# A change to a kernel

A Trainium2 kernel in raw Bass. Each change is traced through the code before it is run; then its result is given, and at the end why.

## The inputs

From the reference program:

~~~python
D_MODEL = 1024
BATCH = 1
SEQ = 256
DEPTH = 2
DEC_BATCH = 1
DEC_SEQ = 256
PAST_LEN = 128
PLE_DIM = 256
N_MIXERS = 2
N_MLA_LAYERS = (DEPTH + 1) // 2
N_GDN_LAYERS = DEPTH // 2
MLA_HEADS = 8
MLA_NOPE_DIM = 128
MLA_ROPE_DIM = 64
MLA_V_DIM = 128
MLA_Q_LORA = 256
MLA_KV_LORA = 128
MLA_IN_DIM = MLA_Q_LORA + MLA_KV_LORA + MLA_ROPE_DIM
ROPE_THETA = 10000.0
Q_BLOCK = 128
GDN_HEADS = 8
GDN_DK = 128
GDN_DV = 128
GDN_CONV = 5
GDN_CHUNK = 64
GDN_QKV_DIM = 2 * GDN_HEADS * GDN_DK + GDN_HEADS * GDN_DV
GDN_IN_DIM = GDN_QKV_DIM + GDN_HEADS * GDN_DV + 4 * GDN_HEADS
N_EXPERTS = 16
D_EXPERT = 1024
EC_CAPACITY_FACTOR = 2
NORM_EPS = 1e-6
kernel_name = 'hybrid_mla_gdn_ec_encoder'
~~~

The reference program's inputs, by name, type and shape:

~~~text
x_prompt: float32 [1, 256, 1024]
x_sample: float32 [1, 256, 1024]
p_prompt: float32 [2, 1, 256, 256]
p_sample: float32 [2, 1, 256, 256]
norm_mix_g: float32 [2, 1024]
norm_ffn_g: float32 [2, 1024]
norm_ple_g: float32 [2, 1024]
final_norm_g: float32 [1024]
mla_w_in: float32 [1, 1024, 448]
mla_q_norm_g: float32 [1, 256]
mla_w_qb: float32 [1, 256, 1536]
mla_kv_norm_g: float32 [1, 128]
mla_w_kvb: float32 [1, 128, 2048]
mla_w_out: float32 [1, 1024, 1024]
gdn_w_in: float32 [1, 1024, 4128]
gdn_conv_w: float32 [1, 5, 3072]
gdn_A_log: float32 [1, 2, 8]
gdn_dt_bias: float32 [1, 2, 8]
gdn_norm_g: float32 [1, 128]
gdn_w_out: float32 [1, 1024, 1024]
moe_w_router: float32 [2, 1024, 16]
moe_w_gate: float32 [2, 16, 1024, 1024]
moe_w_up: float32 [2, 16, 1024, 1024]
moe_w_down: float32 [2, 16, 1024, 1024]
ple_w_proj: float32 [2, 256, 1024]
ple_w_gate: float32 [2, 1024, 1024]
~~~

## The kernel

This version passes the check below. Parts that the changes do not touch are left out, as marked.

~~~python
from contextlib import ExitStack
import numpy as np
import concourse.bass as bass
from concourse import mybir
P = 128
F32 = mybir.dt.float32
U32 = mybir.dt.uint32
ALU = mybir.AluOpType
ACT = mybir.ActivationFunctionType
AX_X = mybir.AxisListType.X
D = 1024
KD = D // P
NS = 2
SEQ = 256
T = NS * SEQ
NJ = T // P
NT = SEQ // P
# ... lines 18 to 21 left out
LAT = QL + KVL + ROPE
SCALE = (NOPE + ROPE) ** -0.5
PLE = 256
NE = 16
FE = 1024
CAP = 2 * SEQ // NE
NSLOT = 8
SLOTW = 4096
HALF = 512
GRP = 4
NQ = NE // GRP
# ... lines 33 to 39 stand in the diff
ROW_MIX, ROW_FFN, ROW_PLE, ROW_QN, ROW_KVN = 0, 16, 32, 48, 50
ROW_GDN = 51
NROWS = 52
GH = 8
CONV = 5
GQKV = 3 * D
# ... lines 46 to 55 left out
class Stage:
    def __init__(self, sem, name, n, readers, before=None):
        self.name, self.n, self.readers = name, n, readers
        self.filled = before.filled if before else sem(name + "_in_psum")
        self.read = before.read if before else {r: sem(f"{name}_read_{r}") for r in dict.fromkeys(readers)}
# ... lines 61 to 71 left out
        before = [x for x in range(i % len(self.readers)) if self.readers[x] == r]
# ... lines 73 to 97 left out
def trunk_kernel(nc, x_prompt, x_sample, p_prompt, p_sample, norm_mix_g, norm_ffn_g, norm_ple_g,
# ... lines 99 to 102 left out
    with ExitStack() as ctx:
        def sb(name, shape, dt=F32):
            return ctx.enter_context(nc.sbuf_tensor(name, shape, dt))
        def sem(name):
            return ctx.enter_context(nc.semaphore(name))
# ... lines 108 to 110 left out
        xn = sb("xn", [P, NJ, D])
        xt = sb("xt", [P, KD, T])
        work = sb("work", [P, D])
        ident = sb("ident", [P, P])
        ones = sb("ones", [P, P])
        diag32 = sb("diag32", [P, 32])
        gains = sb("gains", [P, 64])
        ffn_gains = sb("ffn_gains", [P, 4, 4])
        ss = sb("ss", [P, 32])
        rs = sb("rs", [P, 32])
# ... lines 121 to 126 stand in the diff
        cs = sb("cs", [P, 2, NT, ROPE // 2])
        wr = sb("wr", [P, KD, 2, NE])
        tri = sb("tri", [P, 4, P])
        hid_t = sb("hid_t", [P, 2, 4, P])
        blocks = sb("blocks", [P, 2 * LEVELS, 32], mybir.dt.uint8)
        conv_w = sb("conv_w", [P, CONV * 24])
# ... lines 133 to 136 left out
        psum = ctx.enter_context(nc.psum_tensor("banks", [P, NBANK, HALF], F32))
        def slot(n, k, w):
            return ring[:, n, 0:k * w].rearrange("p (k w) -> p k w", k=k)
# ... lines 140 to 155 left out
        qrr = xt[:, 4:8, :].rearrange("p k t -> p (k t)").rearrange("p (j w) -> p j w", j=NJ)
        ot = xt[:, :, :]
        flat_x = xn[:, :, :].rearrange("p j d -> p (j d)")
        mo_t1, mo_t2 = (flat_x[:, 2048 * a:2048 * a + 2048].rearrange("p (k w) -> p k w", k=4) for a in range(2))
        mo_s1, mo_s2 = (misc[:, 1024 * a:1024 * a + 1024].rearrange("p (k t) -> p k t", k=4) for a in range(2))
        mo_p1, mo_q, mo_w = (misc[:, o:o + 1024].rearrange("p (t w) -> p t w", t=NT) for o in (2816, 3840, 4864))
# ... lines 162 to 168 stand in the diff
        sg, hid = work[:, 0:HALF], work[:, HALF:D]
        aff = fac[:, 0, :, :].rearrange("p j e -> p (j e)").rearrange("p (n s e) -> p n s e", n=NT, s=NS)
# ... lines 171 to 174 left out
        soft = work[:, 640:704].rearrange("p (j e) -> p j e", j=NJ)
        topv = sb("topv", [32, CAP])
# ... lines 177 to 183 stand in the diff
            return ring[:, ple_slot(l, 0), 2048:3072].rearrange("p (j w) -> p j w", j=NJ)
        def ptt(l):
# ... lines 186 to 237 left out
        def stage(name, n, readers, add=True, before=None):
# ... lines 239 to 314 left out
        def piece(kind, n, kh):
            if kind == "down":
                return (6 * n + 8 if n < NE - 1 else NPIECE - 2) + kh
            first = 6 * n - 2 if n else 0
            return first + (2 if kind == "up" else 0) + kh
# ... lines 320 to 328 stand in the diff
        def last_user(r):
            return max(x for x in range(NPIECE) if slot_of(0, x) == place(0, r))
        def nth_load(l, m):
            return sum(slot_of(l, x) == slot_of(l, m) for x in range(m + 1))
        def ple_slot(l, n):
            return place(l, 2 + n)
        PER_LAYER = {"p_t_in_psum": 2, "p_t_read": 2, "pp_in_psum": 8, "pp_read": 8,
                     "gather_in_psum": 4 * NQ, "gather_read_act": 2 * NQ, "gather_read_dve": 2 * NQ,
# ... lines 337 to 342 stand in the diff
        for l in range(2):
# ... lines 344 to 393 left out
            L.s_pg = stage("ple_gate", 14, ["act"] * 2 + ["dve"] * 12, before=L.s_pxt)
# ... lines 395 to 407 stand in the diff
        soft_e, soft_n = sem("router_exp"), sem("router_softmax")
        top_done, onehot_done, gcol_in, gcol_done = sem("top_done"), sem("onehot_done"), sem("gcol_in_psum"), sem("gcol_done")
        gdn_in, alog_in = sem("w_ba_in"), sem("alog_in")
        conv_done, silu_q, sq16 = (sem(x) for x in ("conv_done", "qkv_silu", "head_squares"))
        sums_done, kfac_done, lb_done = sem("sums_done"), sem("k_factors"), sem("beta_log")
        ba_exp, ba_dve, fac_done = sem("ba_exp"), sem("ba_dve"), sem("factors")
        w_comb_done, x_comb_dve, x_comb_pool = sem("weight_sums"), sem("token_sums_dve"), sem("token_sums_pool")
        gm_done, atm_done, m32_done, mc_done, u1_init, t1_done, uf_done, t64_done, zeroed = (
            sem(x) for x in ("gm_done", "masked_decay", "m_blocks_done", "m_compact_done", "u_init", "t_level_done",
                             "u_spread_done", "t64_done", "core_zeroed"))
        mo_weights, mo_tokens, mo_pool, mo_added = (sem(x) for x in ("out_weight_sums", "out_token_sums", "out_added_pool", "out_added"))
        o_sq, o_sum, o_sqrt, gated = sem("o_squares"), sem("o_sums"), sem("o_sqrt"), sem("gated")
        gdn_out1_in = sem("gdn_out1_in")
        fg_in = sem("fg_in")
# ... lines 422 to 428 stand in the diff
        for n, key in enumerate(["w_lat", "w_qb", "w_kvb", "w_mo0", "w_mo1"]):
            take(key, n)
# ... lines 431 to 437 stand in the diff
            use[f"ple_p{l}"] = (loaded[ple_slot(l, 0)], 16 * count[ple_slot(l, 0)])
# ... lines 439 to 442 left out
        expert_w = {"gate": moe_w_gate, "up": moe_w_up, "down": moe_w_down}
# ... lines 444 to 447 left out
        norm_no = {n: i for i, n in enumerate(norms)}
        @block.sync
        def _(sp):
            for j in range(NJ):
                x = (x_prompt, x_sample)[j // NT]
                sp.dma_start(h[:, j, :], x[0, (j % NT) * P:(j % NT + 1) * P, :]).then_inc(x_in[j], 16)
            wl = mla_w_in[0].rearrange("(k p) n -> p k n", p=P)
            sp.dma_start(w_lat[:, 0:4, :], wl[:, 0:4, :]).then_inc(lat_in, 16)
            sp.dma_start(w_lat[:, 4:8, :], wl[:, 4:8, :]).then_inc(loaded[0], 16)
            sp.dma_start(w_qb, mla_w_qb[0].rearrange("(k p) n -> p k n", p=P)).then_inc(loaded[1], 16)
            sp.dma_start(w_kvb, mla_w_kvb[0]).then_inc(loaded[2], 16)
            wo = mla_w_out[0].rearrange("(k p) n -> p k n", p=P)
            for f in range(2):
                sp.dma_start(w_mo[f], wo[:, :, f * HALF:(f + 1) * HALF]).then_inc(loaded[3 + f], 16)
            def load_piece(l, m):
                if m < 4:
                    kind, n = ("gate", "up")[m // 2], 0
                elif m >= NPIECE - 2:
                    kind, n = "down", NE - 1
                else:
                    n = (m - 4) // 6 + 1
                    kind = ("gate", "up", "down")[(m - 4) % 6 // 2]
                    n -= kind == "down"
                kh = m % 2
                slot_n = slot_of(l, m)
# ... lines 473 to 483 stand in the diff
                if l == 1:
                    sp.wait_ge(moe_sem["w_used"], NPIECE)
                    wi = gdn_w_in[0].rearrange("(k p) n -> p k n", p=P)
                    sp.dma_start(wba[:, :, :], wi[:, :, 4 * D:4 * D + 32]).then_inc(gdn_in, 16)
                    for u in range(8):
                        if u >= 2:
                            v = u - 2
                            sp.wait_ge(*(s_qkv.full(part_no(v, P4) + 1) if v < 6 else s_z.full(4 * (v - 5))))
                        sp.dma_start(slot(6 + u % 2, KD, HALF), wi[:, :, u * HALF:(u + 1) * HALF]).then_inc(loaded[6 + u % 2], 16)
                    wo = gdn_w_out[0].rearrange("(k p) n -> p k n", p=P)
                    sp.wait_ge(*core["d"].full(16))
                    sp.dma_start(gw_out[1], wo[:, :, HALF:D]).then_inc(gdn_out1_in, 16)
                    sp.wait_ge(*core["z6"].full(QS))
                    sp.dma_start(gw_out[0], wo[:, :, 0:HALF]).then_inc(loaded[2], 16)
# ... lines 498 to 501 left out
                else:
# ... lines 503 to 519 stand in the diff
                        for s, x in enumerate((p_prompt, p_sample)):
                            sp.dma_start(pin(l)[:, NT * s:NT * s + NT, :],
                                         x[l, 0].rearrange("(j p) d -> p j d", p=P)).then_inc(loaded[n], 16)
                    sp.wait_ge(moe_sem["w_used"], user_before(m) + 1 + L.done["w_used"])
                    load_piece(l, m)
                wg = ple_w_gate[l].rearrange("(k p) n -> p k n", p=P)
                for f in range(2):
                    sp.wait_ge(moe_sem["w_used"], last_user(4 + f) + 1 + L.done["w_used"])
                    n = ple_slot(l, 2 + f)
                    sp.dma_start(slot(n, KD, HALF), wg[:, :, f * HALF:(f + 1) * HALF]).then_inc(loaded[n], 16)
                if l == 1:
                    sp.wait_ge(moe_sem["scat_in_psum"], 8 * NQ + L.done["scat_in_psum"])
                    sp.dma_start(fg, final_norm_g.partition_broadcast(P)).then_inc(fg_in, 16)
            for j in range(NJ):
                y = (y_prompt, y_sample)[j // NT]
                sp.wait_ge(out_ready, j + 1)
                sp.dma_start(y[0, (j % NT) * P:(j % NT + 1) * P, :], xn[:, j, :]).then_inc(out_done, 16)
            sp.wait_ge(out_done, 16 * NJ)
        @block.gpsimd
        def _(pool):
# ... lines 540 to 546 left out
            link(pool.affine_select(out=ident[:, :], in_=ident[:, :], compare_op=ALU.not_equal, fill=1.0,
                                    base=0, pattern=[[-1, P]], channel_multiplier=1))
            pool.sem_inc(ident_done, 1)
            link(pool.memset(diag32[:, :], 0.0))
            for g in range(4):
                link(pool.affine_select(out=diag32[:, :], in_=diag32[:, :], compare_op=ALU.not_equal, fill=1.0,
                                        base=-32 * g, pattern=[[-1, 32]], channel_multiplier=1))
# ... lines 554 to 693 left out
        def added(eng, name, j, f):
            i = norm_no[name]
            prev = norms[i - 1] if i else None
            if prev is None:
                eng.wait_ge(x_in[j], 16)
# ... lines 699 to 705 left out
            elif prev in ("ffn0", "ffn1"):
                eng.wait_ge(moe_sem["scat_free"], 8 * NQ * int(prev[3]) + 8 * (NQ - 1) + 2 * j + f + 1)
            else:
                eng.wait_ge(ple_added, 2 * NJ * int(prev[3]) + PLE_ORDER.index((j, f)) + 1)
        def norm_quarters(act, name, sigmoid):
            n = 4 * NJ * norm_no[name]
            def square(j, f):
                added(act, name, j, f)
                act.activation(work[:, f * HALF:(f + 1) * HALF], h[:, j, f * HALF:(f + 1) * HALF], ACT.Square, scale=1.0 / 32,
                               accum_out=half_ss[:, 2 * j + f:2 * j + f + 1]).then_inc(sq_done, 1)
            def with_eps(j, f, count):
                square(j, f)
                act.wait_ge(sq_done, n + count - 1)
                s = half_ss[:, 2 * j + f:2 * j + f + 1]
# ... lines 720 to 726 stand in the diff
                    act.wait_ge(rstd_done, NJ * norm_no[name] + j + 1)
                    dst, src = half(j, 0, name)
                    act.activation(dst, src, ACT.Copy, scale=rstd[:, j:j + 1]).then_inc(xn_act, 1)
# ... lines 730 to 755 left out
        def norm_act(act, name, j):
            i = norm_no[name]
            f_last = 0 if name in ("ffn0", "mix1", "last") and j >= NT else 1
            for f in (1 - f_last, f_last):
                added(act, name, j, f)
                junk = xn[:, j, f * HALF:(f + 1) * HALF] if name[:3] == "ple" else work[:, f * HALF:(f + 1) * HALF]
                s = half_ss[:, 2 * j + f:2 * j + f + 1]
                act.activation(junk, h[:, j, f * HALF:(f + 1) * HALF], ACT.Square, scale=1.0 / 32, accum_out=s).then_inc(sq_done, 1)
                if f != f_last and name[:3] != "ple":
# ... lines 765 to 771 stand in the diff
                act.activation(dst, src, ACT.Copy, scale=rstd[:, j:j + 1]).then_inc(xn_act, 1)
        def normed(name, j):
            return NJ * (norm_no[name] - 1) + j + 1
# ... lines 775 to 779 left out
        def xt_out(eng, which, st, row, from_=None):
# ... lines 781 to 791 left out
        def _(act):
# ... lines 793 to 815 left out
            for j in range(NJ):
                act.wait_ge(*s_lat.full(j + 1))
                row = psum[:, banks.bank(s_lat, j), 0:LAT]
# ... lines 819 to 836 left out
            for i in range(18):
                if i < 16:
# ... lines 839 to 842 left out
                    for qh in range(2):
                        ins = act.activation(prob[:, i % 2, qh * SEQ:(qh + 1) * SEQ],
                                             psum[:, b, qh * SEQ:(qh + 1) * SEQ], ACT.Exp,
                                             bias=rs[:, 16 + 2 * (i % 2) + qh:17 + 2 * (i % 2) + qh], scale=SCALE,
# ... lines 847 to 1068 left out
            for l in LAYERS:
# ... lines 1070 to 1088 left out
                def gather_out(q):
                    for kp in (0, 2):
                        act.wait_ge(moe_sem["gather_in_psum"], 4 * q + kp + 1 + L.done["gather_in_psum"])
                        for k in (2 * kp, 2 * kp + 1):
                            src = psum[:, 6, (k % 2) * 256:(k % 2 + 1) * 256].rearrange("p (s e c) -> p s e c", s=NS, e=GRP)
                            dst = xg[:, q % 2, k, :, :].rearrange("p e (s c) -> p s e c", s=NS)
                            ins = act.activation(dst, src, ACT.Copy, scale=ffn_gain(8 * l + k))
                        ins.then_inc(moe_sem["gather_read_act"], 1)
                def project_out(part):
                    for i in range(4 * part, 4 * part + 4):
# ... lines 1099 to 1104 stand in the diff
                        act.wait_ge(moe_sem["w_used"], piece("gate", ex, 1) + 1 + L.done["w_used"])
                        if ex:
# ... lines 1107 to 1115 stand in the diff
                            project_out(1)
# ... lines 1117 to 1123 stand in the diff
                        if ex == PPE + 1:
                            project_out(0)
                    elif ex % GRP == 2:
                        gather_out(ex // GRP + 1)
# ... lines 1128 to 1138 left out
        def _(pe):
            def turn_xn(st, name, late=None):
                def turn(k, j):
                    if k % 4 == 0:
                        pe.wait_ge(xn_dve if k >= 4 else xn_act, normed(name, j))
# ... lines 1144 to 1326 left out
            def gdn_pe():
# ... lines 1328 to 1341 left out
                for u in range(6):
# ... lines 1343 to 1354 left out
                    if u == 0:
                        pe.wait_ge(ba_dve, 3)
                        banks.claim(pe, s_cum, 0)
                        for a, masks_ in enumerate(((TRI_LE, TRI_GE), (TRI_GT, TRI_LT))):
                            for d in range(2):
                                c0 = 32 * (2 * a + d)
# ... lines 1361 to 1422 left out
                def build_kk(q, a):
                    d, s, n, j = lane(q, a)
                    i, c0, tok = 4 * q + a, GH + 4 * (q // 2), slice(j * P, (j + 1) * P)
# ... lines 1426 to 1430 left out
                def build_qk(q, a):
                    d, s, n, j = lane(q, a)
                    c0, tok = 4 * (q // 2), slice(j * P, (j + 1) * P)
                    four(build_banks, "qk", 4 * q + a, lambda g: qkv[:, GH + c0 + g, tok], lambda g: qkv[:, c0 + g, tok])
                def level_z(q, v):
# ... lines 1436 to 1440 left out
                    for u in range(16):
                        r0, c0 = 32 * (u % 4), P * (u // 4)
# ... lines 1443 to 1517 left out
                def with_state(name, q, a):
                    d, s, n, j = lane(q, a)
                    i, c0 = 4 * (q // 2) + a, (GH if name == "ks" else 0) + 4 * (q // 2)
# ... lines 1521 to 1659 left out
            for l in LAYERS:
# ... lines 1661 to 1685 left out
                def turn_onehot(q):
                    if q == 0:
                        pe.wait_ge(gcol_done, l + 1)
                    elif q == 1:
                        pe.wait_ge(moe_sem["gather_read_dve"], 4 + L.done["gather_read_dve"])
# ... lines 1691 to 1697 stand in the diff
                    for q in range(NQ):
# ... lines 1699 to 1705 stand in the diff
                    for kp in kps:
                        if q and kp < 2:
                            if q >= 2:
                                pe.wait_ge(moe_sem["scat_free"], 8 * (q - 1) + L.done["scat_free"])
# ... lines 1710 to 1715 left out
                        for k in range(2):
                            for s in range(NS):
# ... lines 1718 to 1745 stand in the diff
                    pe.wait_ge(moe_sem["hid_done"], n + 1 + L.done["hid_done"])
                    if n:
                        pe.wait_ge(moe_sem["hid_t_done"], n + L.done["hid_t_done"])
                    for ft in range(4):
                        mm = pe.transpose(psum[:, 4, ft * P:(ft + 1) * P], hid[:, ft * P:(ft + 1) * P], ident[:, :])
                    mm.then_inc(moe_sem["hid_t_in_psum"], 1)
                def scatter(q):
                    if q == 0:
                        L.s_st.wait_read(pe, 3)
                    if q == NQ - 1:
                        pe.wait_ge(moe_sem["hid_done"], NE + L.done["hid_done"])
                    pe.wait_ge(moe_sem["y_read_act"], GRP * (q + 1) + L.done["y_read_act"])
                    pe.wait_ge(moe_sem["y_read_dve"], GRP * (q + 1) + L.done["y_read_dve"])
                    for g in range(8):
                        j, f = g // 2, g % 2
                        if q == NQ - 1 and g >= 2:
                            if g >= 6:
                                pe.wait_ge(moe_sem["scat_free"], 8 * q + g - 5 + L.done["scat_free"])
                        elif g >= 2:
                            pe.wait_ge(moe_sem["scat_free"], 8 * q + g - 1 + L.done["scat_free"])
# ... lines 1766 to 1770 left out
                        else:
                            pe.wait_ge(moe_sem["scat_free"], 8 * q + L.done["scat_free"])
# ... lines 1773 to 1780 left out
                def turn_p():
                    wait_use(pe, f"ple_p{l}")
                    for k in range(2):
                        who = ("act", "dve")[k]
                        pe.wait_ge(moe_sem["gather_read_" + who], 2 * NQ + L.done["gather_read_" + who])
# ... lines 1786 to 1805 left out
                for ex in range(NE + 1):
                    if ex < NE:
                        q, i = ex // GRP, ex % GRP
                        if i == 0 and q:
                            for who in ("act", "dve"):
                                pe.wait_ge(moe_sem["gather_read_" + who], 2 * (q + 1) + L.done["gather_read_" + who])
                        if ex >= 2:
# ... lines 1813 to 1819 stand in the diff
                        if i == 1 and q:
                            scatter(q - 1)
                        if i == 2 and q + 1 < NQ:
# ... lines 1823 to 1826 left out
                        if ex == PPE + 2:
# ... lines 1828 to 1837 stand in the diff
                            pe.wait_ge(onehot_done, 4 * (l + 1))
                            weigh()
                            for q in range(NQ):
                                turn_onehot(q)
                scatter(NQ - 1)
                turn_xn(L.s_pxt, f"ple{l}", (moe_sem["scat_free"], 8 * NQ * (l + 1)))
# ... lines 1844 to 1864 left out
        def _(dve):
# ... lines 1866 to 1869 left out
                dve.wait_ge(dve_link, n[0])
# ... lines 1871 to 1877 stand in the diff
                                             op0=ALU.mult, op1=ALU.mult).then_inc(out_ready, 1)
                else:
                    dst, src = half(j, 1, name)
                    dve.tensor_scalar(dst, src, rstd[:, j:j + 1], None, ALU.mult).then_inc(xn_dve, 1)
                    if name[:3] == "ple" and j < NJ - 1:
                        dst, src = half(j, 0, name)
                        dve.tensor_scalar(dst, src, rstd[:, j:j + 1], None, ALU.mult).then_inc(xn_act, 1)
# ... lines 1885 to 1892 left out
            xt_out(dve, "dve", s_xt0, ROW_MIX)
            for j in range(NJ):
                dve.wait_ge(sq_done, 4 * j + 4)
                dve.tensor_scalar(lat_eps[:, j:j + 1], half_ss[:, 2 * j:2 * j + 1], half_ss[:, 2 * j + 1:2 * j + 2], EPS, ALU.add, ALU.mult)
                dve.reciprocal(rstd[:, j:j + 1], rstd[:, j:j + 1]).then_inc(rstd_done, 1)
            def build_masks():
                dve.wait_ge(consts, 1)
                row, col, dif, sh = (ring[:, 7, a * 32:(a + 1) * 32].bitcast(mybir.dt.int32) for a in range(4))
                side32 = ring[:, 7, 128:192].rearrange("p (a w) -> p a w", a=2)
# ... lines 1902 to 1904 left out
                link(dve.tensor_single_scalar(row, row, 31, ALU.bitwise_and))
                link(dve.tensor_tensor(dif, row, col, ALU.bitwise_xor))
# ... lines 1907 to 1913 left out
            for j in range(NJ):
                dve.wait_ge(lat_sq, 3 * j + 3)
                dve.reciprocal(rs[:, 4 + 2 * j:6 + 2 * j], rs[:, 4 + 2 * j:6 + 2 * j]).then_inc(lat_rstd, 1)
                dve.wait_ge(lat_rstd, j + 1)
                row = psum[:, banks.bank(s_lat, j), 0:LAT]
                dve.tensor_scalar(lat[:, j, 0:QL], row[:, 0:QL], rs[:, 4 + 2 * j:5 + 2 * j], None, ALU.mult)
                dve.tensor_scalar(lat[:, j, QL:QL + KVL], row[:, QL:QL + KVL], rs[:, 5 + 2 * j:6 + 2 * j], None, ALU.mult).then_inc(lat_norm, 1)
                dve.tensor_scalar(lat[:, j, QL + KVL:LAT], row[:, QL + KVL:LAT], rstd[:, j:j + 1], None, ALU.mult).then_inc(s_lat.freed(j)[0], 1)
# ... lines 1922 to 2043 left out
            def gdn_dve():
# ... lines 2045 to 2340 left out
                for i in range(2 * NJ):
                    j, f = i // 2, i % 2
                    dve.wait_ge(*s_go.full(i + 1))
                    hv = h[:, j, f * HALF:(f + 1) * HALF]
# ... lines 2345 to 2348 left out
            for l in LAYERS:
# ... lines 2350 to 2357 left out
                dve.tensor_tensor(soft, lg, rs[:, 12:16].unsqueeze(2).to_broadcast([P, NJ, NE]), ALU.subtract).then_inc(soft_n, 1)
# ... lines 2359 to 2381 left out
                for t in range(NT):
                    dve.wait_ge(*L.s_ib.full(t + 1))
                    dve.tensor_tensor(rank.rearrange("p (s n) e -> p s n e", s=NS)[:, :, t, :],
                                      picked[:, t, :].rearrange("p (s e) -> p s e", s=NS),
# ... lines 2386 to 2396 stand in the diff
                    for i in range(GRP):
# ... lines 2398 to 2400 left out
                    for q in range(1, NQ, 2):
# ... lines 2402 to 2406 left out
                def gather_out(q):
                    for kp in (1, 3):
                        dve.wait_ge(moe_sem["gather_in_psum"], 4 * q + kp + 1 + L.done["gather_in_psum"])
                        for k in (2 * kp, 2 * kp + 1):
                            src = psum[:, 7, (k % 2) * 256:(k % 2 + 1) * 256].rearrange("p (s e c) -> p s e c", s=NS, e=GRP)
# ... lines 2412 to 2414 left out
                def scatter_add(q):
                    for g in range(8):
# ... lines 2417 to 2423 stand in the diff
                            s = half_ss[:, 2 * j:2 * j + 1]
                            dve.tensor_scalar(s, s, EPS, None, ALU.add).then_inc(sq_done, 1)
# ... lines 2426 to 2428 left out
                for ex in range(NE + 1):
# ... lines 2430 to 2442 left out
                                dve.tensor_copy(ptt(l)[:, k, :], psum[:, 6 + k, :]).then_inc(moe_sem["p_t_read"], 1)
                    if ex:
# ... lines 2445 to 2452 stand in the diff
                dve.wait_ge(moe_sem["scat_free"], 8 * NQ + L.done["scat_free"])
# ... lines 2454 to 2464 left out
                def gated_add(j, f):
                    n = PLE_ORDER.index((j, f)) + 1 + 8 * l
                    dve.wait_ge(ple_sig, n)
                    b, hv = ple_block(j, f), h[:, j, f * HALF:(f + 1) * HALF]
                    link(dve.tensor_tensor(b, b, pp(l)[:, j, f * HALF:(f + 1) * HALF], ALU.mult))
                    dve.tensor_tensor(hv, hv, b, ALU.add).then_inc(ple_added, 1)
                L.s_pxt.wait_read(dve, KD - 1)
                dve.wait_ge(moe_sem["pp_read"], 8 + L.done["pp_read"])
                dve.wait_ge(moe_sem["w_used"], NPIECE * (l + 1))
# ... lines 2474 to 2534 left out
~~~

## The check

Each version is built for the chip and then run in the instruction-level simulator with its race detector on. The run must end, and the outputs must be finite and agree with the reference within bounds. A version can fail by a data race, a semaphore race, a deadlock, NaN or inf, wrong values, a read of memory that it has not written, or a refusal by the build. The simulator fills memory that was never written with NaN and refuses most reads of bytes that still belong to an earlier tile.

## Change 1, to the kernel above

~~~diff
--- before.py
+++ after.py
@@ -33,7 +33,7 @@
 NTOK = NS * CAP
 NPIECE = 6 * NE
 NARROW = 60
-EXTRA = 8
+EXTRA, SECOND, THIRD, AGAIN = 8, 9, 10, 19
 PPE = 10
 LAYERS = range(2)
 NBANK = 8
@@ -121,6 +121,7 @@
         eps = sb("eps", [P, 1])
         half_ss = sb("half_ss", [P, 2 * NJ + 1])
         rstd = sb("rstd", [P, NJ])
+        rms = sb("rms", [P, NJ])
         pick = sb("pick", [P, 4, 32])
         sums = sb("sums", [P, NJ, 16])
         kfac = sb("kfac", [P, 2, NJ, GH])
@@ -162,7 +163,8 @@
         def h_part(s, t, f):
             return h[:, NT * s + t, f * HALF:(f + 1) * HALF]
         rows = misc[0:64, 5632:5760]
-        oh = xt[:, 0:4, :]
+        flat_k = xt[:, :, :].rearrange("p k t -> p (k t)")
+        oh = flat_k[:, 0:2048].rearrange("p (q j c) -> p q j c", q=NQ, j=NJ)
         sc = xt[:, 4:8, :].rearrange("p q (j t) -> p q j t", j=NJ)
         xg = misc[:, 0:4096].rearrange("p (b k e c) -> p b k e c", b=2, k=KD, e=GRP)
         ybuf = misc[:, 4096:6144].rearrange("p (s d) -> p s d", s=NS)
@@ -177,7 +179,9 @@
         ramp = sb("ramp", [P, CAP])
         gcol = sb("gcol", [P, NQ, NS])
         first_down = misc[:, 2048:6144].rearrange("p (k w) -> p k w", k=4)
-        second_down = xt[:, 4:8, :].rearrange("p k t -> p (k t)").rearrange("p (k w) -> p k w", k=2)
+        second_rows = flat_k[:, 1024:4096].rearrange("p (k w) -> p k w", k=3)
+        second_last = (flat_k[:, 512:1024], hid_t[:, 1, :, :].rearrange("p a w -> p (a w)"))
+        third_gate = h[:, :, :]
         def w_proj(l):
             return ring[:, ple_slot(l, 0), 0:2048].rearrange("p (k w) -> p k w", k=2)
         def pin(l):
@@ -320,9 +324,11 @@
         def place(l, r):
             return (6, 7, 0, 1, 2, 5, 3, 4)[r % NSLOT] if l == 0 else (r + 3) % NSLOT
         def slot_of(l, m):
-            if m == EXTRA:
-                return NSLOT
-            n = {EXTRA + 1: 9, EXTRA + 2: 8}.get(m, m - (m > EXTRA))
+            if EXTRA <= m <= THIRD:
+                return NSLOT + m - EXTRA
+            if m == AGAIN:
+                return NSLOT + THIRD - EXTRA
+            n = m + 2 if m < EXTRA else m - 1 if m < AGAIN else m - 2
             return place(l, n if n < NARROW else (4, 5, 6, 7, 0, 1)[(n - NARROW) % 6])
         def user_before(m):
             return max(x for x in range(m) if slot_of(0, x) == slot_of(0, m))
@@ -337,6 +343,8 @@
                      "w_used": NPIECE, "silu_done": NE, "hid_done": NE, "hid_t_in_psum": NE, "hid_t_done": NE,
                      "y_read_act": NE, "y_read_dve": NE, "scat_in_psum": 8 * NQ, "scat_free": 8 * NQ}
         moe_sem = {n: sem(n) for n in PER_LAYER}
+        def down_bank(n):
+            return 4 if n == NE - 1 else 5
         def scatter_bank(q, g):
             return g - 2 if q == NQ - 1 and 2 <= g < 6 else 6 + g % 2
         lay = []
@@ -395,13 +403,15 @@
             banks.skip(2)
         lat_in = sem("w_lat_first_half_loaded")
         vec_in, tab_in, out_done = sem("vec_in"), sem("tab_in"), sem("out_done")
-        x_in = [sem(f"x_in{j}") for j in range(NJ)]
+        x_in = [sem(f"rows_in{j}") for j in range(NJ)]
+        last_in = x_in[:3]
+        def rows_in(l):
+            return 16 * (l + 2)
         consts, ident_done = sem("consts"), sem("ident_done")
         act_link, dve_link, pool_link = sem("act_link"), sem("dve_link"), sem("pool_link")
         sq_done, rstd_done, xn_act, xn_dve = sem("sq_done"), sem("rstd_done"), sem("xn_act"), sem("xn_dve")
         lat_sq, lat_rstd = sem("lat_squares"), sem("lat_rstd")
-        loaded = [sem(f"slot{n}_loaded") for n in range(NSLOT)] + [sem("first_down_loaded")]
-        second_in, last_in = sem("second_down_half_loaded"), sem("last_piece_half_loaded")
+        loaded = [sem(f"slot{n}_loaded") for n in range(NSLOT)] + [sem("first_down_loaded"), sem("second_down_loaded"), sem("third_gate_loaded")]
         ple_added, ple_sig = sem("ple_added"), sem("ple_sigmoid")
         soft_max_done, prob_done, prob_scaled = sem("row_max_done"), sem("prob_done"), sem("prob_scaled")
         lat_norm, rope_k, rope_q = sem("lat_norm"), sem("rope_k"), sem("rope_q")
@@ -422,7 +432,7 @@
         out_ready = sem("out_ready")
         block = ctx.enter_context(nc.Block())
         use = {}
-        count = [0] * (NSLOT + 1)
+        count = [0] * (NSLOT + 3)
         def take(key, n):
             count[n] += 1
             use[key] = (loaded[n], 16 * count[n])
@@ -431,7 +441,7 @@
         for l in range(2):
             lay[l].base = list(count)
             for m in range(NPIECE):
-                count[slot_of(l, m)] += 1
+                count[slot_of(l, m)] += 3 if m == SECOND else 1
             for key, n in ((f"ple_p{l}", 0), (f"ple_g0{l}", 2), (f"ple_g1{l}", 3)):
                 take(key, ple_slot(l, n))
             count[ple_slot(l, 0)] += 2
@@ -473,11 +483,19 @@
                 src = expert_w[kind][l, n].rearrange("(a p k) n -> p a k n", a=2, k=4)
                 if m == EXTRA:
                     sp.dma_start(first_down, src[:, kh, :, :]).then_inc(loaded[slot_n], 16)
-                elif m == EXTRA + 1:
-                    sp.dma_start(slot(slot_n, 4, D)[:, 2:4, :], src[:, kh, 2:4, :]).then_inc(loaded[slot_n], 16)
-                elif m == NPIECE - 1:
-                    sp.dma_start(slot(slot_n, 4, D)[:, 0:2, :], src[:, kh, 0:2, :]).then_inc(last_in, 16)
-                    sp.dma_start(slot(slot_n, 4, D)[:, 2:4, :], src[:, kh, 2:4, :]).then_inc(loaded[slot_n], 16)
+                elif m == SECOND:
+                    sp.dma_start(second_rows, src[:, kh, 0:3, :]).then_inc(loaded[slot_n], 16)
+                    for f in range(2):
+                        sp.dma_start(second_last[f], src[:, kh, 3, f * HALF:(f + 1) * HALF]).then_inc(loaded[slot_n], 16)
+                elif m in (THIRD, AGAIN):
+                    sp.dma_start(third_gate, src[:, kh, :, :]).then_inc(loaded[slot_n], 16)
+                elif m >= NPIECE - 2:
+                    sp.dma_start(slot(slot_n, 4, D)[:, 0:2, :], src[:, kh, 0:2, :]).then_inc(last_in[m - NPIECE + 2], 16)
+                    if m == NPIECE - 1:
+                        sp.dma_start(slot(slot_n, 4, D)[:, 2, :], src[:, kh, 2, :]).then_inc(last_in[2], 16)
+                        sp.dma_start(slot(slot_n, 4, D)[:, 3, :], src[:, kh, 3, :]).then_inc(loaded[slot_n], 16)
+                    else:
+                        sp.dma_start(slot(slot_n, 4, D)[:, 2:4, :], src[:, kh, 2:4, :]).then_inc(loaded[slot_n], 16)
                 else:
                     sp.dma_start(slot(slot_n, 4, D), src[:, kh, :, :]).then_inc(loaded[slot_n], 16)
             for l in LAYERS:
@@ -503,17 +521,19 @@
                     frees = [s_av.freed(15)] * NSLOT
                     frees[5] = (gated, 2 * NJ)
                     frees[2] = s_go.full(8)
-                for m in range(NSLOT):
+                for m in ((0, 1, 2, 3, 6, 7, 4, 5), (1, 2, 3, 4, 6, 7, 0, 5))[l]:
                     sp.wait_ge(*frees[slot_of(l, m)])
                     load_piece(l, m)
                 if l == 0:
                     sp.wait_ge(mo_added, 6)
                 load_piece(l, EXTRA)
+                for s in (xn_act, xn_dve):
+                    sp.wait_ge(s, NJ * (norm_no[f"ffn{l}"] + 1))
+                load_piece(l, THIRD)
                 sp.wait_ge(*L.s_lg.full(1))
-                src = expert_w["down"][l, 0].rearrange("(a p k) n -> p a k n", a=2, k=4)
-                sp.dma_start(second_down, src[:, 1, 0:2, :]).then_inc(second_in, 16)
-                for m in (EXTRA + 2, EXTRA + 1, *range(EXTRA + 3, NPIECE)):
-                    if m == NARROW + 7:
+                load_piece(l, SECOND)
+                for m in range(THIRD + 1, NPIECE):
+                    if m == NARROW + 8:
                         sp.wait_ge(moe_sem["w_used"], last_user(2) + 1 + L.done["w_used"])
                         n = ple_slot(l, 0)
                         sp.dma_start(w_proj(l), ple_w_proj[l].rearrange("(k p) n -> p k n", p=P)).then_inc(loaded[n], 16)
@@ -720,7 +740,7 @@
                 act.activation(s, s, ACT.Identity, bias=eps[:, :]).then_inc(sq_done, 1)
             def root(j, count):
                 act.wait_ge(sq_done, n + count)
-                act.activation(rstd[:, j:j + 1], half_ss[:, 2 * j:2 * j + 1], ACT.Sqrt,
+                act.activation(rms[:, j:j + 1], half_ss[:, 2 * j:2 * j + 1], ACT.Sqrt,
                                bias=half_ss[:, 2 * j + 1:2 * j + 2]).then_inc(sq_done, 1)
             def scaled(j):
                 if name != "last":
@@ -765,7 +785,7 @@
                     act.wait_ge(sq_done, 4 * (NJ * i + j) + 1)
                     act.activation(s, s, ACT.Identity, bias=eps[:, :]).then_inc(sq_done, 1)
             act.wait_ge(sq_done, 4 * (NJ * i + j) + 3)
-            act.activation(rstd[:, j:j + 1], s, ACT.Sqrt, bias=half_ss[:, 2 * j + 1 - f_last:2 * j + 2 - f_last]).then_inc(sq_done, 1)
+            act.activation(rms[:, j:j + 1], s, ACT.Sqrt, bias=half_ss[:, 2 * j + 1 - f_last:2 * j + 2 - f_last]).then_inc(sq_done, 1)
             if name not in ("mix0", "last") and (name[:3] != "ple" or j == NJ - 1):
                 act.wait_ge(rstd_done, NJ * i + j + 1)
                 dst, src = half(j, 0, name)
@@ -1099,6 +1119,10 @@
                         act.wait_ge(moe_sem["pp_in_psum"], i + 1 + L.done["pp_in_psum"])
                         act.activation(pp(l)[:, i // 2, (i % 2) * HALF:(i % 2 + 1) * HALF], psum[:, 6 + i % 2, :],
                                        ACT.Copy).then_inc(moe_sem["pp_read"], 1)
+                def hidden_in(n):
+                    act.wait_ge(moe_sem["hid_t_in_psum"], n + 1 + L.done["hid_t_in_psum"])
+                    act.activation(hid_t[:, n % 2, :, :], psum[:, 4, :].rearrange("p (k c) -> p k c", k=4),
+                                   ACT.Copy).then_inc(moe_sem["hid_t_done"], 1)
                 gather_out(0)
                 for ex in range(NE + 1):
                     if ex < NE:
@@ -1107,9 +1131,10 @@
                             act.wait_ge(moe_sem["hid_done"], ex + L.done["hid_done"])
                         act.activation(sg, psum[:, 2 * (ex % 2), :], ACT.Silu).then_inc(moe_sem["silu_done"], 1)
                     if ex:
-                        act.wait_ge(moe_sem["hid_t_in_psum"], ex + L.done["hid_t_in_psum"])
-                        act.activation(hid_t[:, (ex - 1) % 2, :, :], psum[:, 4, :].rearrange("p (k c) -> p k c", k=4),
-                                       ACT.Copy).then_inc(moe_sem["hid_t_done"], 1)
+                        if ex < NE:
+                            hidden_in(ex - 1)
+                        if ex == NE - 1:
+                            hidden_in(ex)
                         if ex % GRP == 2 and ex // GRP + 1 < NQ:
                             gather_out(ex // GRP + 1)
                         if ex == PPE + 2:
@@ -1117,7 +1142,7 @@
                         act.wait_ge(moe_sem["w_used"], piece("down", ex - 1, 1) + 1 + L.done["w_used"])
                         i = (ex - 1) % GRP
                         for s in range(NS):
-                            ins = act.activation(ybuf[32 * i:32 * i + 32, s, 0:HALF], psum[32 * s:32 * s + 32, 5, :], ACT.Copy)
+                            ins = act.activation(ybuf[32 * i:32 * i + 32, s, 0:HALF], psum[32 * s:32 * s + 32, down_bank(ex - 1), :], ACT.Copy)
                         ins.then_inc(moe_sem["y_read_act"], 1)
                         if ex == 3:
                             scatter_weights()
@@ -1691,7 +1716,7 @@
                     else:
                         L.s_st.wait_read(pe, q - 2)
                     for j in range(NJ):
-                        mm = pe.transpose(psum[:, 6 + q % 2, j * P:(j + 1) * P], oh[:, j, q * P:(q + 1) * P], ident[:, :])
+                        mm = pe.transpose(psum[:, 6 + q % 2, j * P:(j + 1) * P], oh[:, q, j, :], ident[:, :])
                     mm.then_inc(L.s_st.filled, 1)
                 def weigh():
                     pe.wait_ge(moe_sem["gather_read_act"], 4 + L.done["gather_read_act"])
@@ -1699,7 +1724,7 @@
                         for s in range(NS):
                             c0 = NS * GRP * q + GRP * s
                             for t in range(NT):
-                                mm = pe.matmul(psum[:, 6, c0:c0 + GRP], oh[:, NT * s + t, q * P:(q + 1) * P], aff[:, t, s, GRP * q:GRP * q + GRP],
+                                mm = pe.matmul(psum[:, 6, c0:c0 + GRP], oh[:, q, NT * s + t, :], aff[:, t, s, GRP * q:GRP * q + GRP],
                                                start=(t == 0), stop=(t == NT - 1))
                     mm.then_inc(gcol_in, 1)
                 def gather(q, kps=range(4)):
@@ -1718,28 +1743,31 @@
                                 o = psum[:, 6 + kp % 2, k * 256 + s * P:k * 256 + (s + 1) * P]
                                 c0 = (2 * kp + k) * P
                                 for t in range(NT):
-                                    mm = pe.matmul(o, xn[:, NT * s + t, c0:c0 + P], oh[:, NT * s + t, q * P:(q + 1) * P],
+                                    mm = pe.matmul(o, xn[:, NT * s + t, c0:c0 + P], oh[:, q, NT * s + t, :],
                                                    start=(t == 0), stop=(t == NT - 1))
                         mm.then_inc(moe_sem["gather_in_psum"], 1)
                 def unit_product(kind, n, bank, tokens, ahead={}):
                     for kh in range(2):
                         m = piece(kind, n, kh)
                         r = slot_of(l, m)
-                        w = [first_down if m == EXTRA else slot(r, 4, D)] * 4
-                        if m == EXTRA + 1:
-                            pe.wait_ge(second_in, 16 * (l + 1))
-                            w = [second_down, second_down] + w[2:]
-                        elif m == NPIECE - 1:
-                            pe.wait_ge(last_in, 16 * (l + 1))
+                        if m >= NPIECE - 2:
+                            pe.wait_ge(last_in[m - NPIECE + 2], rows_in(l))
                         else:
-                            pe.wait_ge(loaded[r], 16 * (L.base[r] + nth_load(l, m)))
+                            pe.wait_ge(loaded[r], 16 * (L.base[r] + (3 if m == SECOND else nth_load(l, m))))
+                        def row(k, f):
+                            if m == SECOND and k == 3:
+                                return second_last[f]
+                            w = (first_down, second_rows, third_gate)[r - NSLOT] if r >= NSLOT else slot(r, 4, D)
+                            return w[:, k, f * HALF:(f + 1) * HALF]
                         for k in range(4):
                             if 4 * kh + k in ahead:
                                 ahead[4 * kh + k]()
-                            if k == 2 and m in (EXTRA + 1, NPIECE - 1):
+                            if k == 2 and m == NPIECE - 1:
+                                pe.wait_ge(last_in[2], rows_in(l))
+                            elif k == 2 and m == NPIECE - 2 or k == 3 and m == NPIECE - 1:
                                 pe.wait_ge(loaded[r], 16 * (L.base[r] + nth_load(l, m)))
                             for f in range(2):
-                                mm = pe.matmul(psum[64 * f:64 * f + 64, bank, :], tokens(4 * kh + k), w[k][:, k, f * HALF:(f + 1) * HALF],
+                                mm = pe.matmul(psum[64 * f:64 * f + 64, bank, :], tokens(4 * kh + k), row(k, f),
                                                start=(kh == 0 and k == 0), stop=(kh == 1 and k == 3))
                         mm.then_inc(moe_sem["w_used"], 1)
                 def turn_hidden(n):
@@ -1813,7 +1841,7 @@
                             pe.wait_ge(moe_sem["hid_done"], ex - 1 + L.done["hid_done"])
                         unit_product("gate", ex, 2 * (ex % 2), lambda k: xg[:, q % 2, k, i, :],
                                      {} if ex else {4: rest_of_gather, 6: lambda: gathered(2, "dve")})
-                    if ex:
+                    if 0 < ex < NE:
                         turn_hidden(ex - 1)
                     if ex < NE:
                         unit_product("up", ex, 2 * (ex % 2) + 1, lambda k: xg[:, q % 2, k, i, :])
@@ -1828,10 +1856,12 @@
                             project_p(1)
                     if ex:
                         pe.wait_ge(moe_sem["hid_t_done"], ex + L.done["hid_t_done"])
-                        if ex >= 2:
+                        if 2 <= ex < NE:
                             pe.wait_ge(moe_sem["y_read_act"], ex - 1 + L.done["y_read_act"])
                             pe.wait_ge(moe_sem["y_read_dve"], ex - 1 + L.done["y_read_dve"])
-                        unit_product("down", ex - 1, 5, lambda k: hid_t[:, (ex - 1) % 2, k % 4, 64 * (k // 4):64 * (k // 4) + 64])
+                        unit_product("down", ex - 1, down_bank(ex - 1),
+                                     lambda k: hid_t[:, (ex - 1) % 2, k % 4, 64 * (k // 4):64 * (k // 4) + 64],
+                                     {4: lambda: turn_hidden(NE - 1)} if ex == NE - 1 else {})
                         if ex == PPE + 1:
                             project_p(0)
                         if ex == 3:
@@ -1871,7 +1901,7 @@
             def norm(name, j):
                 i = norm_no[name]
                 dve.wait_ge(sq_done, 4 * NJ * i + (ROOT_AT[j] if name in ("mix1", "last") else 4 * j + 4))
-                dve.reciprocal(rstd[:, j:j + 1], rstd[:, j:j + 1]).then_inc(rstd_done, 1)
+                dve.reciprocal(rstd[:, j:j + 1], rms[:, j:j + 1]).then_inc(rstd_done, 1)
                 dve.wait_ge(rstd_done, NJ * i + j + 1)
                 if name == "last":
                     dve.scalar_tensor_tensor(out=xn[:, j, :], in0=h[:, j, :], scalar=rstd[:, j:j + 1], in1=fg,
@@ -2386,11 +2416,12 @@
                                       psum[:, banks.bank(L.s_ib, t), 0:32].rearrange("p (s e) -> p s e", s=NS),
                                       ALU.mult).then_inc(L.s_ib.freed(t)[0], 1)
                 L.s_ib.wait_read(dve, 1)
-                for q in range(NQ):
-                    dve.tensor_tensor(oh[:, :, q * P:(q + 1) * P].rearrange("p j (e c) -> p j e c", c=CAP),
+                def onehot(q):
+                    dve.tensor_tensor(oh[:, q, :, :].rearrange("p j (e c) -> p j e c", c=CAP),
                                       rank[:, :, GRP * q:GRP * q + GRP].unsqueeze(3).to_broadcast([P, NJ, GRP, CAP]),
                                       ramp[:, :].unsqueeze(1).unsqueeze(1).to_broadcast([P, NJ, GRP, CAP]),
                                       ALU.is_equal).then_inc(onehot_done, 1)
+                onehot(0)
                 def scatter_weights():
                     dve.wait_ge(gcol_in, l + 1)
                     g0 = psum[:, 6, 0:NQ * NS * GRP].rearrange("p (q s e) -> p q s e", q=NQ, s=NS)
@@ -2417,7 +2448,14 @@
                         j, f = g // 2, g % 2
                         dve.wait_ge(moe_sem["scat_in_psum"], 8 * q + g + 1 + L.done["scat_in_psum"])
                         hv = h[:, j, f * HALF:(f + 1) * HALF]
-                        dve.tensor_tensor(hv, hv, psum[:, scatter_bank(q, g), :], ALU.add).then_inc(moe_sem["scat_free"], 1)
+                        if q == 0:
+                            dve.scalar_tensor_tensor(out=hv.rearrange("p (q k) -> p q k", k=4),
+                                                     in0=xn[:, j, f * HALF:(f + 1) * HALF].rearrange("p (k q) -> p q k", k=4),
+                                                     scalar=rms[:, j:j + 1],
+                                                     in1=psum[:, scatter_bank(q, g), :].rearrange("p (q k) -> p q k", k=4),
+                                                     op0=ALU.mult, op1=ALU.add).then_inc(moe_sem["scat_free"], 1)
+                        else:
+                            dve.tensor_tensor(hv, hv, psum[:, scatter_bank(q, g), :], ALU.add).then_inc(moe_sem["scat_free"], 1)
                         if q == NQ - 1 and f == 1:
                             i = NJ * norm_no[f"ple{l}"] + j
                             dve.wait_ge(sq_done, 4 * i + 1)
@@ -2445,8 +2483,11 @@
                         dve.wait_ge(moe_sem["w_used"], piece("down", ex - 1, 1) + 1 + L.done["w_used"])
                         i = (ex - 1) % GRP
                         for s in range(NS):
-                            ins = dve.tensor_copy(ybuf[32 * i:32 * i + 32, s, HALF:D], psum[64 + 32 * s:96 + 32 * s, 5, :])
+                            ins = dve.tensor_copy(ybuf[32 * i:32 * i + 32, s, HALF:D], psum[64 + 32 * s:96 + 32 * s, down_bank(ex - 1), :])
                         ins.then_inc(moe_sem["y_read_dve"], 1)
+                        if ex == 1:
+                            for q in range(1, NQ):
+                                onehot(q)
                         if ex == 3:
                             scatter_weights()
                 scatter_add(NQ - 1)
~~~

### Trace

1. Inventory of the hunks.
- Constants: `EXTRA, SECOND, THIRD, AGAIN = 8, 9, 10, 19`.
- New SBUF tensor `rms` [P, NJ], 16 bytes per partition.
- `oh` becomes a q-major view of `xt[:, 0:4]`. `second_rows` and `second_last` lie in `xt` and `hid_t[:, 1]`. `third_gate` is all of `h`.
- `slot_of` gets three pseudo slots, 8, 9 and 10. Most of the other pieces are renumbered.
- `down_bank`: bank 4 for the last expert, else 5.
- `x_in[:3]` is reused as `last_in`, with `rows_in(l)`. `loaded` has 11 entries, `count` has 11, and SECOND counts 3.
- `load_piece` gets new branches, for SECOND, THIRD/AGAIN and the last two pieces.
- SP: new load order, new waits on `xn_act` and `xn_dve`, then THIRD, `s_lg`, SECOND and the rest.
- The square root goes to `rms`, and the reciprocal reads `rms`.
- ACT: `hidden_in`, with the last one moved to ex 15. PE: `oh` indices, `row(k, f)`, the last turn moved into the down product of expert 14.
- DVE: one-hots 1 to 3 moved to ex 1. `scatter_add(0)` rebuilds `h` from `xn * rms + psum`.

2. Pieces. m=8 gives (m-4)//6+1 = 1, kind index 4//2 = 2, so down of expert 0, kh 0. m=9 is down 0, kh 1. m=10 is gate 2, kh 0. m=19 has 15//6+1 = 3 and 3//2 = 1, so up 3, kh 1. Each is four rows of 1024, the shape of `h` (NJ=4, D=1024). Shapes fit.

3. Slot numbering. m=0..7 give n=2..9; in layer 0 that is slots 0, 1, 2, 5, 3, 4, 6, 7. m=11 gives n=10, so slot 0, last user m=0. m=18 gives n=17, m=20 gives n=18, and m=95 gives n=93. There is no gap: 96 pieces less four special ones fill n=2..93. For m=19 `user_before` is 10, so the load waits for `w_used` >= 11 past the base. That protects gate 2's rows.

4. Counts. SECOND issues one DMA for rows 0..2 and two for row 3, three increments of 16, matched by `count += 3` and `L.base[r] + 3`. Only the full total is waited on. THIRD then AGAIN on slot 10 give `nth_load` 1 then 2, and AGAIN starts only after THIRD was used. Consistent.

5. Reused semaphores. `x_in[0]` holds 16 after the row load. Layer 0 takes it to 32 = `rows_in(0)`, layer 1 to 48. For m=94 rows 0..1 are on `last_in[0]`; for m=95 rows 0..1 are on `last_in[1]` and row 2 on `last_in[2]`. PE waits on the same three, and on `loaded[r]` at k==2 for m=94 and k==3 for m=95. This closes.

6. Rebuilding `h`. The normed rows are `xn = h * rstd`; the gain is applied later in `gather_out` through `ffn_gain`. Since `rms` is the root and `rstd` its reciprocal, `xn * rms` returns `h`. `in0` is SBUF and `in1` is the only PSUM tensor, so the operands are legal for VectorE. `scatter(0)` is issued by PE at ex 5, after up 3 at ex 3, and matmuls complete in program order, so h's borrowed weights are finished with. The permutation depends on `half`, whose lines are left out.

7. The new SP wait. The lines are:
`for s in (xn_act, xn_dve): sp.wait_ge(s, NJ * (norm_no[f"ffn{l}"] + 1))`.
What values do these semaphores reach after the ffn0 norm? The first norm is mix0: its DVE code waits for `sq_done` at `4 * j + 4`, which is the formula with index 0. Then ffn0 is index 1, so SP waits for 4 * 2 = 8.

8. Who increments them? In `norm_act` the `xn_act` increment is under `if name not in ("mix0", "last")`. mix0's DVE block prints a tensor_scalar and a reciprocal with `rstd_done`, and no `xn_dve`. So mix0 contributes nothing. The printed helper agrees: `return NJ * (norm_no[name] - 1) + j + 1`, which for ffn0 gives 1, 2, 3, 4, the values PE waits for before it reads `xn`. If mix0 had added 4, those PE waits would be met before the rows existed. For ffn0, ACT gives one `xn_act` per j and DVE's `norm` one `xn_dve` per j: 4 each.

9. So after ffn0 both counters stand at 4, and SP wants 8. Where would 5..8 come from? From the ple0 norm. Its `added` has prev ffn0 and waits for `scat_free` at `8 * NQ * 0 + 8 * (NQ - 1) + 2 * j + f + 1`, at least 25. That needs the last scatter of layer 0, hence `hid_done` at 16 and all experts' products.

10. Can PE get there with SP parked? SP has issued pieces 0..7 and EXTRA (8). THIRD, SECOND and all later pieces come after the wait in the same SP program. PE does gate 0 and up 0 (m=0..3), gate 1 and up 1 (m=4..7), down 0 kh 0 from `first_down`, then waits for `loaded[9]` for m=9, whose DMAs were never issued. Without them `w_used` stops at 9 and `scat_free` never reaches 25. No other queue loads experts in the printed lines. The cycle SP -> xn counters -> ple0 norm -> scatter -> SECOND -> SP is closed.

11. Could `norms` be ordered otherwise, so that the threshold is 4? That would need ffn0 at index 0, yet `normed` would then give 0 or less for every j and `added` would take the `x_in` branch for it. The list itself is left out, but these formulas fix the index at 1.

12. Remaining places, briefly. One-hots 1..3 at ex 1 come after `w_used` for down 0, when the `xt` region of `second_rows` is done with; gathers 1..3 need them only later, though the gating line for q=1 is partly unseen. The last expert's down uses bank 4 after `hid_t_done` 16, which means ACT has read bank 4. The turn inside down 14 waits for `hid_done` 16, produced from up 15, which is issued earlier. The new tensor `rms` takes 16 bytes per partition. No build refusal shows in these.

13. Weighing. The certain fault on every schedule is the threshold one norm too high: 8 against a reachable 4. Nothing before that point shows a race or an illegal operand. The forecast is that the run stops in layer 0, with SP waiting on the xn counters and PE on the second down piece.

Verdict before the run: it deadlocks (chance of passing: 5 in 100).

### Result

The version read memory that it had not written, or went out of bounds.

~~~text
RuntimeError: Attempt to read data for sbuf tensor rstd (id: 21) accessed memory that's uninitialized
~~~

## Trying a fix

The message names `rstd` (id 21), read before any write. The change sends the root of `norm_act` to `rms`, mix0 included, and `norm` now reads `rms`. The DVE loop for mix0 is separate: after `sq_done` reaches `4 * j + 4` it still runs `dve.reciprocal(rstd[:, j:j + 1], rstd[:, j:j + 1])`, so at j = 0 its input was never written. Its input has to become `rms`; sending mix0's root back to `rstd` would need a name test in ACT. Behind it stands the wait of steps 7 to 10: `normed` gives 4 for ffn0's last row, yet SP asks for 8, which only ple0 supplies, after the pieces SP withholds. The threshold has to be `NJ * norm_no[f"ffn{l}"]`: 4, then likely 16.

~~~diff
--- before.py
+++ after.py
@@ -529,5 +529,5 @@
                 load_piece(l, EXTRA)
                 for s in (xn_act, xn_dve):
-                    sp.wait_ge(s, NJ * (norm_no[f"ffn{l}"] + 1))
+                    sp.wait_ge(s, NJ * norm_no[f"ffn{l}"])
                 load_piece(l, THIRD)
                 sp.wait_ge(*L.s_lg.full(1))
@@ -1925,5 +1925,5 @@
                 dve.wait_ge(sq_done, 4 * j + 4)
                 dve.tensor_scalar(lat_eps[:, j:j + 1], half_ss[:, 2 * j:2 * j + 1], half_ss[:, 2 * j + 1:2 * j + 2], EPS, ALU.add, ALU.mult)
-                dve.reciprocal(rstd[:, j:j + 1], rstd[:, j:j + 1]).then_inc(rstd_done, 1)
+                dve.reciprocal(rstd[:, j:j + 1], rms[:, j:j + 1]).then_inc(rstd_done, 1)
             def build_masks():
                 dve.wait_ge(consts, 1)
~~~

Mix0's reciprocal now reads the root that its `sq_done` wait covers, and every printed root and reciprocal agrees on `rms`. SP goes on at 4 in layer 0, once all ffn0 rows have left `h`, so THIRD and SECOND can load. The lower count brings a race if a left-out line of mix0 also raises the xn counters, though `normed` speaks against that. Unseen readers of `h` or `x_in` and the permutation in `half` remain as risks; a pass is likelier than not. Chance of passing: 77 in 100.

The patched version passed the check.

The run confirms that both hunks together pass; neither was tested alone, and the patched version was not run on a chip. The patch cures the fault and gives up no part of the change: SP still waits until every ffn row is normed. "every printed root and reciprocal agrees on `rms`" is too wide: `dve.reciprocal(rs[:, 4 + 2 * j:6 + 2 * j]` works on `rs`. That mix0 raises neither counter rests partly on left-out lines.

## Why change 1 failed

An in-place arithmetic operation like this reciprocal needs an earlier writer of its operand; the check refuses its read of unwritten memory. Before the change ACT wrote the root into `rstd`, so mix0's in-place reciprocal had its input; after it the root goes to `rms`, and no printed line writes `rstd` before that reciprocal reads it. On a chip the reciprocal would take whatever `rstd` held, and that result scales the columns `QL + KVL:LAT` of the latent rows through `rstd[:, j:j + 1]`, so the numbers would be wrong.

The trace in hindsight. Step 8 looked at the deciding loop. It describes mix0's DVE block as "a tensor_scalar and a reciprocal with `rstd_done`" and checks only its increments, never its operand. Step 1 had written "the reciprocal reads `rms`" as if there were one reciprocal; there are two into `rstd`, and the diff edits one. Listing every printed use of `rstd` as an input, and asking who still writes it, would have shown the unwritten read before the run.

Step 13's "Nothing before that point shows a race or an illegal operand" is therefore false: mix0 precedes ffn0. The stall in steps 7 to 11 follows from the printed arithmetic, and the patched version drops the `+ 1`, but no run showed that stall by itself. Step 13 and the verdict forecast it as the end of the run, but the run ended earlier, at the unwritten read.

To carry over. When a change redirects a producer's output to a new buffer, list every remaining reader of the old name, in-place operations and special first-iteration copies included, and find for each an earlier writer of the value it needs. Do this for the earliest code in program order before ranking a later deadlock first.
